# A change to a kernel

A Trainium2 kernel in raw Bass. Each change is traced through the code before it is run; then its result is given, and at the end why.

## The inputs

From the reference program:

~~~python
D_MODEL = 1024
BATCH = 1
SEQ = 256
DEPTH = 2
DEC_BATCH = 8
DEC_SEQ = 1
PAST_LEN = 2048
PAGE_SIZE = 128
GLA_HEADS = 4
GLA_DK = D_MODEL // 2 // GLA_HEADS
GLA_DV = D_MODEL // GLA_HEADS
GLA_RANK = 16
GLA_NORMALIZER = 16.0
GLA_CHUNK = 64
ATT_HEADS = 16
ATT_KV_HEADS = 4
ATT_DH = D_MODEL // ATT_HEADS
IDX_HEADS = 8
IDX_DH = 64
TOPK_MAX = 256
ATT_QBLK = 32
N_BUCKETS = 32
MAX_DISTANCE = 128
N_EXPERTS = 64
TOP_K = 8
N_GROUPS = 8
TOPK_GROUPS = 4
EXPERT_FF = 256
SHARED_FF = 256
ROUTE_SCALE = 2.5
MOE_BLK = 128
EPS = 1e-6
N_GLA_LAYERS = (DEPTH + 1) // 2
N_DSA_LAYERS = DEPTH // 2
kernel_name = 'gla_dsa_moe_hybrid_step'
~~~

The reference program's inputs, by name, type and shape:

~~~text
x_prompt: float32 [1, 256, 1024]
x_sample: float32 [8, 1, 1024]
c_prompt: float32 [1, 1024]
c_sample: float32 [8, 1024]
state_gla: float32 [1, 8, 4, 128, 256]
cache_k: float32 [1, 160, 128, 4, 64]
cache_v: float32 [1, 160, 128, 4, 64]
cache_idx_k: float32 [1, 160, 128, 64]
page_table: int32 [8, 16]
rel_bias: float32 [32, 16]
w_ada: float32 [2, 1024, 6144]
b_ada: float32 [2, 6144]
norm_mix: float32 [2, 1024]
norm_ffn: float32 [2, 1024]
norm_final: float32 [1024]
gla_w_in: float32 [1, 1024, 3088]
gla_w_g2: float32 [1, 16, 512]
gla_b_g2: float32 [1, 512]
gla_gnorm: float32 [1, 256]
gla_w_out: float32 [1, 1024, 1024]
dsa_w_in: float32 [1, 1024, 2120]
dsa_idx_ln_g: float32 [1, 64]
dsa_idx_ln_b: float32 [1, 64]
dsa_w_out: float32 [1, 1024, 1024]
moe_w_router: float32 [2, 1024, 64]
moe_router_bias: float32 [2, 64]
moe_w_gate: float32 [2, 64, 1024, 256]
moe_w_up: float32 [2, 64, 1024, 256]
moe_w_down: float32 [2, 64, 256, 1024]
shared_w_gate: float32 [2, 1024, 256]
shared_w_up: float32 [2, 1024, 256]
shared_w_down: float32 [2, 256, 1024]
~~~

## The kernel

This version passes the check below. Parts that the changes do not touch are left out, as marked.

~~~python
from contextlib import ExitStack
import math
import numpy as np
import concourse.bass as bass
from concourse import mybir
from concourse.bass import IndirectOffsetOnAxis, ds
F32 = mybir.dt.float32
BF16 = mybir.dt.bfloat16
I32 = mybir.dt.int32
U32 = mybir.dt.uint32
ALU = mybir.AluOpType
ACT = mybir.ActivationFunctionType
AX = mybir.AxisListType.X
P = 128
D = 1024
KT = D // P
SEQ, DEC = 256, 8
TOK = SEQ + DEC
TP = 3 * P
TT = 3
GH, GDK, GDV, CH = 4, 128, 256, 64
NE, TOPK, NG, TOPG, FF = 64, 8, 8, 4, 256
CAP = 64
NOV = 34
# ... lines 25 to 112 left out
    row = np.zeros(NDSAI, np.int32)
    for i, shift in enumerate(DIGITS[:-1]):
        row[7 * i:7 * i + 7] = np.arange(1, 8) << shift
    row[70] = 1
    return np.broadcast_to(row, (P, NDSAI)).copy()
VROW = {"mix": 0, "ffn": 16, "final": 32, "gnorm": 40, "bg2": 42, "lng": 46, "lnb": 47}
def build(nc, ins, outs):
    ctx = ExitStack()
    with ctx:
# ... lines 122 to 124 left out
        def S(name):
            if name not in sems:
                sems[name] = ctx.enter_context(nc.semaphore(name))
            return sems[name]
# ... lines 129 to 143 left out
        PS = ctx.enter_context(nc.psum_tensor("PS", [P, 8, 512], F32))
        cst = sb("cst", [P, NCONST])
        K = {k: cst[:, o:o + w] for k, (o, w) in CONST.items()}
        ring = sb("ring", [P, WS, 3, THIRD])
        xT = sb("xT", [P, KT, TOK])
        hT = sb("hT", [P, KT, TP])
        modT2 = sb("modT", [P, 2, 48, 9])
        modA = sb("modA", [P, KT, 9])
        cT = sb("cT", [P, KT, 32])
        vT = sb("vT", [P, 48])
        bT = sb("bT", [P, 96])
        rstd = sb("rstd", [P, TOK])
        mrow = sb("mrow", [P, 3 * 256])
        shT = sb("shT", [P, KT, TOK])
# ... lines 158 to 162 left out
        AW = 17088
        arena = sb("arena", [P, AW])
# ... lines 165 to 182 left out
        pe, dve, act, pool, sp = nc.tensor, nc.vector, nc.scalar, nc.gpsimd, nc.sync
        dv = Chain(dve, "dve_chain")
        ac = Chain(act, "act_chain")
        def bank(i, n=512):
            return PS[:, i, 0:n]
        def bc(ap, axis, n):
            ap = ap.unsqueeze(axis)
            shape = list(ap.shape)
            shape[axis] = n
            return ap.broadcast_to(shape)
# ... lines 193 to 210 left out
        def load_item(item, thirds):
# ... lines 212 to 214 left out
            for t, src in enumerate(thirds):
                dst = ring[:, s, t, :]
                if len(src.shape) == 3:
                    dst = dst.rearrange("p (k n) -> p k n", n=src.shape[2])
                sp.dma_start(dst, src).then_inc(S(f"slot_loaded{s}"), 16)
# ... lines 220 to 249 left out
        after = [(it_sh[0][0] + i) % WS for i in range(1, WS)]
# ... lines 251 to 282 left out
        def act_setup_loads():
# ... lines 284 to 286 left out
            act.dma_start(vrow[32:40, :], ins["norm_final"].rearrange("(k p) -> k p", p=P)).then_inc(S("setup_in"), 16)
# ... lines 288 to 320 left out
        def dve_setup():
# ... lines 322 to 324 left out
            dve.tensor_copy(ptx[0:DEC, :].rearrange("p (n r) -> p n r", r=8), bc(ptr[0:DEC, :], 2, 8)).then_inc(S("page_rep"), 1)
# ... lines 326 to 332 left out
            dv(dve.tensor_scalar(prow[:], PS[:, 1, 160:168], 8.0, K["row"], ALU.mult, ALU.add))
# ... lines 334 to 387 left out
        def act_ada_sum(u, b):
# ... lines 389 to 399 left out
            act.copy(mrow[:, c0:c0 + width // 4], PS[:, b, 0:width // 4]).then_inc(S("mod_rows"), 1)
        def dve_ada_unit(u, b):
# ... lines 402 to 404 left out
            dve.tensor_tensor(modT2[:, l, f0:f0 + 4 * n, :].rearrange("p (g j) c -> p j g c", j=n),
                              PS[:, b, 0:P * n].rearrange("p (j g c) -> p j g c", j=n, g=4)[:, :, :, 0:9],
                              bc(bT[:, 48 * l + f0:48 * l + f0 + 4 * n].rearrange("p (g j) -> p j g", j=n), 3, 9), ALU.add).then_inc(S("mod_T"), 1)
# ... lines 408 to 426 left out
        def act_late_rows(i, b, b2=None):
# ... lines 428 to 430 left out
            act.copy(late_rows(i)[:, 2, :], PS[:, b2 or b + 1, 0:256]).then_inc(S("mod_rows"), 1)
# ... lines 432 to 441 left out
        def dve_late(i, b, c0):
            dve.wait_ge(S("mod_fold"), i + 2)
            dve.tensor_tensor(modT2[:, 1, 6 * i:6 * i + 6, :], PS[:, b, c0:c0 + 96].rearrange("p (k c) -> p k c", c=16)[:, :, 0:9],
                              bc(bT[:, 48 + 6 * i:54 + 6 * i], 2, 9), ALU.add).then_inc(S("mod_T"), 1)
        norm_sq = arena[:, 0:KT * TOK].rearrange("p (k t) -> p k t", k=KT)
        XSQ = [0, 1, 9, 25, 33]
        COLS = [slice(0, P), slice(P, TOK)]
        def act_norm(n, sqbuf, b, between=None):
            if n % 2:
                for k in range(KT):
                    act.wait_ge(S("mix_added"), 8 * ((n - 1) // 2) + k + 1)
                    act.activation(sqbuf[:, k, :], xT[:, k, :], ACT.Square).then_inc(S("x_sq"), 1)
            elif n:
                for h in range(2):
                    for k in range(KT):
                        act.wait_ge(S("ffn_added"), 16 * (n // 2 - 1) + 8 * h + k + 1)
                        act.activation(sqbuf[:, k, COLS[h]], xT[:, k, COLS[h]], ACT.Square).then_inc(S("x_sq"), 1)
                for h in range(2):
                    act.wait_ge(S("x_ms"), n + (n // 2 - 1) + h + 1)
                    act.activation(rstd[:, COLS[h]], PS[:, b + h, COLS[h]], ACT.Sqrt, bias=K["eps"]).then_inc(S("x_rms"), 1)
                return
            else:
                act.wait_ge(S("x_new"), n + 1)
                act.activation(sqbuf[:], xT[:], ACT.Square).then_inc(S("x_sq"), 1)
            if between is not None:
                between()
            act.wait_ge(S("x_ms"), n + n // 2 + 1)
            act.activation(rstd[:], PS[:, b, 0:TOK], ACT.Sqrt, bias=K["eps"]).then_inc(S("x_rms"), 1)
        def pe_norm(n, sqbuf, b):
            if n:
                for h in range(2):
                    for k in range(KT):
                        pe.wait_ge(S("x_sq"), XSQ[n] + 8 * h + max(k, 3 * (1 - h)) + 1)
                        m = pe.matmul(PS[:, b + h, COLS[h]], K["ones1024"], sqbuf[:, k, COLS[h]], start=(k == 0), stop=(k == KT - 1))
                    m.then_inc(S("x_ms"), 1)
                return
            for k in range(KT):
                pe.wait_ge(S("x_sq"), XSQ[n] + (k + 1 if n else 1))
                m = pe.matmul(PS[:, b, 0:TOK], K["ones1024"], sqbuf[:, k, :], start=(k == 0), stop=(k == KT - 1))
            m.then_inc(S("x_ms"), 1)
        def pe_warm(n):
            for _ in range(n):
                pe.matmul(PS[:, 7, 0:256], K["ones1024"], cst[:, 0:256], start=True, stop=True)
# ... lines 485 to 489 left out
        def dve_rms(n):
            if n % 2 == 0 and n:
                for h in range(2):
                    dve.wait_ge(S("x_rms"), n + (n // 2 - 1) + h + 1)
# ... lines 494 to 496 left out
            dve.wait_ge(S("x_rms"), n + n // 2 + 1)
# ... lines 498 to 501 left out
        def dve_mod_scale(l, part):
            modT = modT2[:, l]
            scale = modT[:, 24 * part + 8:24 * part + 16, :]
# ... lines 505 to 529 left out
        def act_shift(n, l, part):
            shift = modT2[:, l, 24 * part:24 * part + 8, :]
            for k in range(KT):
                act.wait_ge(S("h_scaled"), KT * (n - 1) + k + 1)
                act.activation(hT[:, k, 0:SEQ], hT[:, k, 0:SEQ], ACT.Identity, bias=shift[:, k, 0:1]).then_inc(S("h_ready"), 1)
# ... lines 535 to 557 left out
        on = [ring[:, it_gout[0][0], 2, D * T:D * T + D] for T in range(2)] + [hT.rearrange("p k t -> p (k t)")[:, 2 * D:2 * D + GDV]]
# ... lines 559 to 736 left out
        def pe_out_proj(items, src, n):
            for k in range(KT):
# ... lines 739 to 747 left out
                m.then_inc(S("mix_out"), 1)
                if k >= 2:
                    pe_norm_tile(2 * n + 1, k - 2)
                if k % 4 == 3:
                    pe.wait_ge(S("mix_out"), 8 * n + k + 1)
# ... lines 753 to 755 left out
        def dve_out_proj(n):
# ... lines 757 to 760 left out
            for k in range(KT):
                dve.wait_ge(S("mix_out"), 8 * n + k + 1)
# ... lines 763 to 765 left out
        def dve_gla():
# ... lines 767 to 769 left out
            for m_ in range(16):
# ... lines 771 to 777 left out
                if m_ == 5:
# ... lines 779 to 783 left out
                    dve.tensor_tensor(d4, c4, c4[:, :, 31:32].broadcast_to([P, GH * 4, CH]), ALU.subtract).then_inc(S("gla_dve"), 1)
                if m_ == 9:
                    dve.wait_ge(S("exps"), 2)
                    dve.tensor_tensor(d4, c4, c4[:, :, 63:64].broadcast_to([P, GH * 4, CH]), ALU.subtract).then_inc(S("gla_dve"), 1)
# ... lines 788 to 816 left out
            for T in range(2):
                dve.wait_ge(S("gla_pe"), GP["att"] + T + 1)
                dve.scalar_tensor_tensor(out=attS[:, T, :, :], in0=bank(2 + T).rearrange("p (h t) -> p h t", h=GH),
                                         scalar=3e38, in1=bc(K["gmask"], 1, GH), op0=ALU.min, op1=ALU.mult).then_inc(S("gla_dve"), 1)
# ... lines 821 to 879 left out
        def act_gla():
# ... lines 881 to 886 left out
            act.activation(Lg, Lg, ACT.Ln, bias=K["ones"][:, 0:1], scale=1.0).then_inc(S("softplus"), 1)
# ... lines 888 to 890 left out
            act.activation(qe, dL, ACT.Exp, scale=-1 / 16).then_inc(S("exps"), 1)
            act.activation(ke, dL, ACT.Exp, scale=1 / 16).then_inc(S("exps"), 1)
            act.wait_ge(S("gla_dve"), GD["dE"] + 1)
            act.activation(dL, dL, ACT.Exp, scale=1 / 16).then_inc(S("exps"), 1)
            act.activation(cL, cL, ACT.Exp, scale=-1 / 16).then_inc(S("exps"), 1)
# ... lines 896 to 902 left out
            for T in range(TT):
# ... lines 904 to 906 left out
                if T < 2:
# ... lines 908 to 911 left out
                    act.activation(oms[:, 0:GH], oms[:, 0:GH], ACT.Sqrt, bias=K["eps"], scale=1 / GDV).then_inc(S("o_rms"), 1)
                else:
                    act.wait_ge(S("so"), DEC)
                    ac(act.activation(on[2], PS[:, 0, 0:GDV], ACT.Square, accum_out=oms[:, 0:1]))
                    act.activation(oms[:, 0:1], oms[:, 0:1], ACT.Sqrt, bias=K["eps"], scale=1 / GDV).then_inc(S("o_rms"), 1)
# ... lines 917 to 922 left out
        def pool_gla():
# ... lines 924 to 942 left out
            pool.dma_start(outs["gla_p"][0, 0].rearrange("h d v -> d h v"), Sst[1]).then_inc(S("out_pool"), 16)
# ... lines 944 to 946 left out
        def store_state(b):
            pool.wait_ge(S("sstate"), b + 1)
            pool.dma_start(outs["gla_s"][0, b].rearrange("h d v -> d h v"), sbuf[b % NS]).then_inc(S("sstate_out"), 16)
        tk = carver()
        tk.at[0] = KT * TOK
# ... lines 952 to 955 left out
        ysb = [tk(D) for _ in range(2)]
# ... lines 957 to 961 left out
        yw = arena[:, 0:3 * D // 2].bitcast(BF16).rearrange("p (c n) -> p c n", c=3)
        iot = tk(TOK)
        Sel = arena[:, tk.at[0]:tk.at[0] + 1344].bitcast(BF16).rearrange("p (t m n) -> p t m n", t=TT, m=7)
        s_, sel, c1, c2, msk, rep = (tk(TT, NE) for _ in range(6))
        gm = tk(24, 8)
        Mf, Wt = tk(TT, NE), tk(TT, NE)
        gs, rank = tk(24), tk(24)
        top8 = tk(TT, 8)
        wsum = tk(TT)
        Mb = tk(TT, NE, dt=BF16)
        Qall, Rall, Rres = tk(TT, NB), tk(TT, NB), tk(TT, NB)
        MV = tk(NB, TT, 5, dt=BF16)
        QT, RT = tk(TT, P), tk(TT, P)
# ... lines 975 to 983 left out
        mix8 = tk(KT, DEC)
        wv = tk(2)
        eT = arena[:, 0:TP]
        accS = xgT[0].rearrange("p k c -> p (k c)")[0:104, 0:256]
        wr = mrow[:, 0:KT * NE].rearrange("p (k e) -> p k e", k=KT)
        rb = mrow[:, 512:512 + NE]
        hrow_d = [nc.dram_tensor(f"h_rows{l}", (TOK, D), F32, kind="Internal").ap() for l in range(2)]
        PER = dict(route_w=32, logits=1, hrow_T=3, hrow_sb=3, route_exp=1, sh_gu=1, mask=1, place=1,
                   sh_h=1, nch=1, base=1, places=1, QR_T=1, OV=1,
                   over_T=1, sh_silu=1, hrow_out=48, acc=1, lists=7, sel=7, sel_used=7, sh_acc=1)
# ... lines 994 to 996 left out
        def M(l, name):
            return S(f"{name}_{l}")
# ... lines 999 to 1003 left out
        def load_expert(s, e, l, sem):
            for t, src in enumerate(expert_w(l, e)):
                dst = ring[:, s, t, :]
                if t == 2:
                    dst = dst.rearrange("p (k n) -> p k n", k=2)
                sp.dma_start(dst, src).then_inc(sem, 16)
        def sp_router(l):
# ... lines 1011 to 1014 left out
            sp.dma_start(wr, ins["moe_w_router"][l].rearrange("(k p) e -> p k e", p=P)).then_inc(S("route_w"), 16)
            sp.dma_start(rb, ins["moe_router_bias"][l:l + 1, :].broadcast_to([P, NE])).then_inc(S("route_w"), 16)
        def sp_moe(l):
            load_item(it_sh[l], [cols(ins["shared_w_gate"][l], 0), cols(ins["shared_w_up"][l], 0),
                                 ins["shared_w_down"][l].rearrange("(k p) n -> p k n", p=P)])
        def sp_experts_first(l):
            for u in range(WS):
# ... lines 1022 to 1027 stand in the diff
                    s = it_ex[l][u][0]
                    sp.wait_ge(M(l, "y"), i * WS + (u - WS + 1))
                    load_expert(s, i * WS + u, l, S(f"slot_loaded{s}"))
            sp.wait_ge(S("lists"), PER["lists"] * l + 7)
            n2 = sp.value_load(npr[0:1, 0:1], min_val=1, max_val=NOV // 2)
            with sp.Fori(0, n2) as i:
                later = (i + 31) >> 5
# ... lines 1035 to 1038 left out
            sp.wait_ge(M(l, "y"), n2 * 2 + NE)
# ... lines 1040 to 1044 left out
        def pe_route(l):
# ... lines 1046 to 1055 left out
            def turn_h(T):
                n = P if T < 2 else DEC
                for half in range(2):
                    for k in range(4):
                        m = pe.transpose(PS[0:n, 1 + 2 * T + half, k * P:(k + 1) * P], hT[:, 4 * half + k, T * P:T * P + n], K["ident"])
# ... lines 1061 to 1065 left out
            for T in range(TT):
                m = pe.transpose(PS[:, 7, T * NE:(T + 1) * NE], eT[0:NE, T * P:(T + 1) * P], K["ident"][0:NE, 0:NE])
# ... lines 1068 to 1084 left out
            for T in range(TT):
                for T2 in range(T + 1):
                    m = pe.matmul(PS[:, 1, T * NE:(T + 1) * NE], (triB if T2 == T else onesB)[:], Mb[:, T2, :], start=(T2 == 0), stop=(T2 == T))
            for T in range(TT):
# ... lines 1089 to 1199 left out
        def pe_body(l, i, n, h2, u, s, wsem, wval, over):
# ... lines 1201 to 1210 left out
            rows = xgT[0 if over else par]
            for k in range(KT):
                for half in range(2):
                    m = pe.matmul(PS[64 * half:64 * half + 64, 5, 0:256].rearrange("p (g n) -> p g n", g=2), rows[:, k, CAP * b:CAP * b + CAP],
# ... lines 1215 to 1225 left out
            pe.transpose(PS[:, 5, 256:384], hm[b], K["ident"]).then_inc(M(l, "th"), 1)
# ... lines 1227 to 1233 left out
            if not isinstance(n, int) or n >= 1:
                pe.wait_ge(M(l, "ysb"), n)
            for kk in range(2):
                for j in range(2):
                    m = pe.matmul(PS[64 * j:64 * j + 64, 7, :], hTt[b][:, kk * CAP:(kk + 1) * CAP],
                                  ring[:, s, 2, kk * D + 512 * j:kk * D + 512 * j + 512], start=(kk == 0), stop=(kk == 1), skip_group_check=True)
# ... lines 1240 to 1247 left out
        def main_and_overflow(eng, l, body, between=None):
# ... lines 1249 to 1257 left out
            n2 = eng.value_load(npr[0:1, 0:1], min_val=1, max_val=NOV // 2)
            with eng.Fori(0, n2) as i:
                for u in range(2):
                    body(i, i * 2 + (NE + u), i + NE // 2, u, True)
            return n2
        def pe_experts(l):
            def body(i, n, h2, u, over):
                s, first = it_ex[l][u]
                if over:
                    pe_body(l, i, n, h2, u, s, M(l, f"over_loaded{u}"), i * 48 + 48, over)
                else:
                    pe_body(l, i, n, h2, u, s, S(f"slot_loaded{s}"), i * 48 + 48 * first, over)
            pe_turn_half(l, 0, 0, 0, 0)
# ... lines 1271 to 1280 stand in the diff
            for k in range(KT):
                m = pe.transpose(PS[:, k // 4, P * (k % 4):P * (k % 4) + P], ysb[0][:, k * P:(k + 1) * P], K["ident"])
                if k % 4 == 3:
                    m.then_inc(S("acc_T"), 1)
            pe.wait_ge(S("acc_row1"), l + 1)
            for k in range(KT):
                q = slice(32 * (k // 2), 32 * (k // 2) + DEC)
                m = pe.transpose(PS[:, 4 + k // 2, DEC * (k % 2):DEC * (k % 2) + DEC], accS[q, P * (k % 2):P * (k % 2) + P], K["ident"][q, q])
            m.then_inc(S("acc_T"), 1)
            pe.wait_ge(S("acc_row0"), 2 * l + 2)
            for k in range(KT):
                m = pe.transpose(PS[:, 2 + k // 4, P * (k % 4):P * (k % 4) + P], ysb[1][:, k * P:(k + 1) * P], K["ident"])
                if k % 4 == 3:
                    m.then_inc(S("acc_T"), 1)
# ... lines 1295 to 1301 left out
        def dve_route(l):
# ... lines 1303 to 1305 left out
            dve.tensor_tensor_scan(iot, K["ones"].broadcast_to([P, TOK]), K["ones"].broadcast_to([P, TOK]), -1.0, ALU.mult, ALU.add)
            dve.tensor_copy(MV[:, :, :, 0], bc(K["pcol"].broadcast_to([P, TT]), 1, NB))
            for T in range(TT):
# ... lines 1309 to 1315 left out
            dv(dve.reciprocal(s_, s_))
            dv(dve.tensor_tensor(sel, s_, bc(rb, 1, TT), ALU.add))
# ... lines 1318 to 1324 left out
            dv(dve.tensor_tensor(v4(c1), bc(g3, 2, 8), bc(g3, 3, 8), ALU.is_gt))
            dv(dve.tensor_tensor(v4(c2), bc(g3, 2, 8), bc(g3, 3, 8), ALU.is_equal))
            dv(dve.tensor_tensor(c2, c2, bc(K["gtri"], 1, TT), ALU.mult))
# ... lines 1328 to 1330 left out
            dv(dve.tensor_tensor(f(msk).rearrange("p (g h) -> p g h", h=8), f(sel).rearrange("p (g h) -> p g h", h=8), bc(rank, 2, 8), ALU.add))
            for T in range(TT):
                ins_ = dve.max(top8[:, T, :], msk[:, T, :])
            dv(ins_)
            for T in range(TT):
# ... lines 1336 to 1340 left out
            dv(dve.reciprocal(wsum, wsum))
# ... lines 1342 to 1403 left out
        def dve_rows(l, par, m, j):
            q = slice(512 * j, 512 * j + 512)
            if j == 0:
                dve.wait_ge(M(l, "ysb"), m * 2 + 2)
# ... lines 1408 to 1410 left out
            dve.tensor_scalar(yw[:, 0, q], ysb[par][:, q], wv[:, par:par + 1], None, ALU.mult).then_inc(part, 1)
            dve.wait_ge(part, m * 6 + (3 * j + 1))
            dve.scalar_tensor_tensor(out=ysb[par][:, q], in0=ysb[par][:, q], scalar=wv[:, par:par + 1], in1=yw[:, 0, q], op0=ALU.mult, op1=ALU.subtract).then_inc(part, 1)
            dve.wait_ge(part, m * 6 + (3 * j + 2))
            dve.tensor_copy(yw[:, 1, q], ysb[par][:, q]).then_inc(part, 1)
            dve.wait_ge(part, m * 6 + (3 * j + 3))
            dve.tensor_tensor(yw[:, 2, q], ysb[par][:, q], yw[:, 1, q], ALU.subtract).then_inc(M(l, "split"), 1)
        def dve_experts(l):
            def body(i, n, h2, u, over):
                b = u % 2
                par = 1 if over else u // 2
                last = None if b or isinstance(h2, int) and h2 == 0 else h2 - 1
                if last is not None:
                    dve_rows(l, 1 if over else 1 - par, last, 0)
                dve.wait_ge(M(l, "sg"), n + 1)
                dve.tensor_tensor(hm[b], sg[b], PS[:, 5, P:2 * P], ALU.mult).then_inc(M(l, "hm"), 1)
                if b == 0:
                    if over:
                        dve_rows(l, 1, last, 1)
                    if not isinstance(h2, int) or h2 >= 2:
                        wait_alone(dve, M(l, "added"), h2 if over else h2 - 1)
                    dve.tensor_copy(wv[:, par:par + 1], LW[:, ds(h2, 1), 1])
                    dve.tensor_scalar(OH[par], iot, LW[:, ds(h2, 1), 0], None, ALU.is_equal).then_inc(M(l, "oh"), 1)
                    if last is not None and not over:
                        dve_rows(l, 1 - par, last, 1)
                if over and b == 1:
                    dve.wait_ge(M(l, "tx"), h2 * 2 + 4)
                    dve.tensor_copy(xgT[0][:, 4:8, :].rearrange("p k c -> p (k c)"), bank(6)).then_inc(M(l, "xgT"), 1)
                if isinstance(n, int):
                    if n in LIST_IN:
                        dve_list(l, LIST_IN[n])
                        if LIST_IN[n] not in (3, 6):
                            dve_sel(l, LIST_IN[n] + 1)
                    elif n == 3:
                        dve_over(l)
                        dve_sel(l, 4)
            n2 = main_and_overflow(dve, l, body)
            dve.tensor_scalar(OHw, iot, LW[:, ds(n2 + (NE // 2 - 1), 1), 0], LW[:, ds(n2 + (NE // 2 - 1), 1), 1], ALU.is_equal, ALU.mult).then_inc(S("oh_last"), 1)
            return n2
        def dve_combine(l, n2):
            dve.wait_ge(S("acc"), 3 * l + 1)
            dve.tensor_copy(accS, PS[0:104, 4, 0:256]).then_inc(S("acc_row1"), 1)
            turned = lambda T, k: PS[:, 2 * T + k // 4, P * (k % 4):P * (k % 4) + P]
            for k in range(KT):
                if k % 4 == 0:
                    dve.wait_ge(S("acc_T"), 5 * l + (k // 4 + 1))
                dve.scalar_tensor_tensor(out=xT[:, k, 0:P], in0=turned(0, k), scalar=modT2[:, l, 40 + k, 0:1], in1=xT[:, k, 0:P],
                                         op0=ALU.mult, op1=ALU.add).then_inc(S("ffn_added"), 1)
            dve.wait_ge(S("acc_T"), 5 * l + 3)
            for j in range(4):
                ins_ = dve.tensor_tensor(mix8[:, 2 * j:2 * j + 2, :], PS[:, 4 + j, 0:2 * DEC].rearrange("p (k t) -> p k t", t=DEC),
                                         modT2[:, l, 40 + 2 * j:42 + 2 * j, 1:9], ALU.mult)
            dv(ins_)
            dve.tensor_tensor(xT[:, :, SEQ:TOK], xT[:, :, SEQ:TOK], mix8, ALU.add)
            for k in range(KT):
                if k % 4 == 0:
                    dve.wait_ge(S("acc_T"), 5 * l + (k // 4 + 4))
                dve.scalar_tensor_tensor(out=xT[:, k, P:SEQ], in0=turned(1, k), scalar=modT2[:, l, 40 + k, 0:1],
                                         in1=xT[:, k, P:SEQ], op0=ALU.mult, op1=ALU.add).then_inc(S("ffn_added"), 1)
            dve.wait_ge(M(l, "gathered0"), (NE // 4 + 1) * 16)
            dve.wait_ge(M(l, "gathered1"), n2 * 16 + (NE // 4 + 1) * 16)
            dve.wait_ge(S("ffn_added"), 2 * KT * (l + 1))
            dve.sem_inc(S("x_new"), 1)
        def act_combine(l):
            act.wait_ge(S("acc"), 3 * l + 2)
            act.copy(ysb[0].rearrange("p (b n) -> p b n", b=2), PS[:, 0:2, :]).then_inc(S("acc_row0"), 1)
            act.wait_ge(S("acc"), 3 * l + 3)
            act.copy(ysb[1].rearrange("p (b n) -> p b n", b=2), PS[:, 2:4, :]).then_inc(S("acc_row0"), 1)
        def act_route(l):
            act.copy(eT[0:NE, TOK:TP], hT[0:NE, 0, TOK:TP])
            route_pe(act, l, "logits")
            act.activation(eT[0:NE, 0:TOK], PS[0:NE, 7, 192:192 + TOK], ACT.Exp, scale=-1.0).then_inc(S("route_exp"), 1)
            for T in range(TT):
                n = P if T < 2 else DEC
                route_pe(act, l, f"hrow_T{T}")
                act.copy(hrow[0:n, T, :], PS[0:n, 1 + 2 * T:3 + 2 * T, :].rearrange("p b n -> p (b n)")).then_inc(S("hrow_sb"), 1)
# ... lines 1487 to 1494 left out
        def act_experts(l):
            def body(i, n, h2, u, over):
# ... lines 1497 to 1502 left out
                act.copy(hTt[b], PS[:, 5, 256:384]).then_inc(M(l, "hT"), 1)
# ... lines 1504 to 1511 left out
                act.copy(ysb[par][q, 512:D], PS[CAP:P, 7, :]).then_inc(M(l, "ysb"), 1)
                if turns and not over:
                    evict_half(h2 + 1, into, 1)
            def evict_half(m, into, half):
                act.wait_ge(M(l, "tx"), m * 2 + (half + 1))
                act.copy(xgT[into][:, 4 * half:4 * half + 4, :].rearrange("p k c -> p (k c)"), bank(6)).then_inc(M(l, "xgT"), 1)
# ... lines 1518 to 1520 left out
        def pool_experts(l):
# ... lines 1522 to 1536 left out
            n2 = main_and_overflow(pool, l, body, all_lists)
            wait_alone(pool, M(l, "y"), n2 * 2 + NE)
        bias_d = nc.dram_tensor("bias_rows", (AH, 384), F32, kind="Internal").ap()
        ohb = arena[:, 12480:12864]
        relb = arena[:, 12864:12880]
        brw = arena[0:AH, 12880:12880 + 384]
        def act_bias_loads():
            act.dma_start(ohb[0:32, :], ins["onehot"]).then_inc(S("bias_in"), 16)
            act.dma_start(relb[0:32, :], ins["rel_bias"]).then_inc(S("bias_in"), 16)
        def pe_bias():
            pe.wait_ge(S("bias_in"), 32)
            pe.wait_ge(S("setup_taken"), 2)
            pe.matmul(PS[0:AH, 6, 0:384], relb[0:32, :], ohb[0:32, :], start=True, stop=True).then_inc(S("bias_mm"), 1)
# ... lines 1550 to 1616 left out
        KTs = [X3[:, 514 * i:514 * i + 514].rearrange("p (q n) -> p q n", q=2) for i in range(4)]
        DC = {k: mrow[:, o:o + w] for k, (o, w) in DSAC.items()}
        digs = mrow[:, NDSAC:NDSAC + NDSAI].bitcast(I32)
        slot_flat = lambda s: ring[:, s, :, :].rearrange("p t n -> p (t n)")
        raw = [slot_flat(hold_raw[0])[:, 2048 * u:2048 * u + 2048].rearrange("p (s n) -> p s n", s=2) for u in range(3)] + [raw6]
        Kg = slot_flat(hold_k[0])[:, 0:4096].rearrange("p (h b n) -> p h b n", h=2, b=DEC)
        Vg = slot_flat(hold_v[0])[:, 0:4096].rearrange("p (h b n) -> p h b n", h=2, b=DEC)
# ... lines 1624 to 1632 stand in the diff
            eng.wait_ge(S("dsa_dve"), DVE_STEP[name])
        def sp_dsa():
            s, n = it_dsa[0]
            src = w_dsa[:, 1536:2120].rearrange("(k p) n -> p k n", p=P)
            for k0, k1 in ((0, 3), (3, 6), (6, 8)):
                sp.dma_start(wide_a(s)[:, k0:k1, :], src[:, k0:k1, :]).then_inc(S(f"slot_loaded{s}"), 16)
# ... lines 1639 to 1646 left out
            sp.dma_start(mrow[:, 0:NDSAC], ins["dsac"]).then_inc(S("dsa_in"), 16)
            sp.dma_start(digs, ins["dsai"]).then_inc(S("dsa_in"), 16)
            for g in range(4):
                sp.dma_start(relb4[32 * g:32 * g + 32, :], ins["rel_bias"]).then_inc(S("dsa_in"), 16)
            sp_ada(1, [4])
            sp.wait_ge(S("bias_out"), 16)
            pe_at(sp, "chunk")
# ... lines 1654 to 1660 left out
        def pool_keys():
            rows = ins["cache_idx_k"][0].rearrange("a (r t) d -> (a r) (t d)", t=16)
            pool.wait_ge(S("setup_taken"), 2)
            for b in range(DEC):
                if b == 6:
                    pool.wait_ge(S("x_new"), 3)
                pool.indirect_dma_start(out=raw[b // 2][:, b % 2, :], out_offset=None, in_=rows,
                                        in_offset=IndirectOffsetOnAxis(ap=prow[:, b:b + 1], axis=0)).then_inc(S("keys_in"), 16)
        def pool_rows():
            rows = [ins[n][0].rearrange("a t h d -> (a t) (h d)") for n in ("cache_k", "cache_v")]
            dve_at(pool, "idx")
            for dst, src, name, hold in ((Kg, rows[0], "kg_in", hold_k), (Vg, rows[1], "vg_in", hold_v)):
                pool.wait_ge(S(f"slot_used{hold[0]}"), hold[1])
                for h in range(2):
                    for b in range(DEC):
                        pool.indirect_dma_start(out=dst[:, h, b, :], out_offset=None, in_=src,
# ... lines 1677 to 1711 left out
        def pe_dsa():
            pe_warm(7)
            for j in range(5):
                pe_tile(j)
                if j == 1:
                    pe.matmul(PS[:, 5, 0:TOK], K["blk64"], kiT, start=True, stop=True).then_inc(S("dsa_pe"), 1)
                elif j == 2:
                    dve_at(pe, "ki_sq")
                    pe.matmul(PS[:, 5, 0:TOK], K["blk64"], dsq, start=True, stop=True).then_inc(S("dsa_pe"), 1)
# ... lines 1721 to 1723 left out
            m.then_inc(S("dsa_pe"), 1)
# ... lines 1725 to 1731 left out
            m.then_inc(S("dsa_pe"), 1)
            dve_at(pe, "wi_sb")
            pe.wait_ge(S("dsa_in"), 16 * 6)
            for T in range(2):
                pe.transpose(PS[:, 4, 8 * T:8 * T + 8], wiT[0:IH, T * P:(T + 1) * P], K["ident"][0:IH, 0:IH])
            pe.matmul(PS[:, 4, 16:24], DC["e8"][0:IH, :], wiT[0:IH, SEQ:TOK], start=True, stop=True).then_inc(S("dsa_pe"), 1)
# ... lines 1738 to 1770 left out
            m.then_inc(S("dsa_pe"), 1)
# ... lines 1772 to 1780 left out
            m.then_inc(S("dsa_pe"), 1)
# ... lines 1782 to 1790 left out
            pe.matmul(PS[:, 0, 2:3], K["m16"], gteq[:, 0:1], start=True, stop=True).then_inc(S("dsa_pe"), 1)
# ... lines 1792 to 1801 left out
            m.then_inc(S("dsa_pe"), 1)
            def logits(it):
# ... lines 1804 to 1807 left out
                for g in range(4):
                    dst = PS[:, g // 2, 256 * (g % 2):256 * (g % 2) + 2 * P] if T else PS[:, it % 2, P * g:P * g + P]
# ... lines 1810 to 1851 left out
            pe.transpose(PS[0:DEC, 6, 128:192], kiT[0:64, SEQ:TOK], K["ident"][0:64, 0:64]).then_inc(S("dsa_pe"), 1)
            for it in range(2, 11):
                if it < 8:
                    logits(it)
                if it == 2:
                    pe.wait_ge(S("tok_rows"), 1)
# ... lines 1858 to 1867 left out
            m.then_inc(S("dsa_pe"), 1)
# ... lines 1869 to 1894 left out
            pe.matmul(PS[:, 0, 255:257], K["m16"], selm, start=False, stop=True, skip_group_check=True).then_inc(S("dsa_pe"), 1)
# ... lines 1896 to 1902 left out
            m.then_inc(S("dsa_pe"), 1)
            pe.matmul(PS[0:DEC, 3, 0:P], selfP, K["ident"], start=True, stop=True).then_inc(S("dsa_pe"), 1)
# ... lines 1905 to 1914 left out
            m.then_inc(S("dsa_pe"), 1)
# ... lines 1916 to 1921 left out
            m.then_inc(S("dsa_pe"), 1)
            pe.wait_ge(S("mix_in"), 2)
            pe_out_proj(it_dout, oT, 1)
        def dve_dsa():
# ... lines 1926 to 1931 left out
            dve.tensor_tensor(dsq, kiT, kiT, ALU.mult).then_inc(S("dsa_dve"), 1)
# ... lines 1933 to 1938 left out
            dve.tensor_scalar(kiT, kiT, vT[:, 46:47], vT[:, 47:48], ALU.mult, ALU.add).then_inc(S("dsa_dve"), 1)
            dve_at(dve, "ki_ln")
            pe_at(dve, "wi")
            dve.tensor_scalar(wiT[0:IH, :], PS[0:IH, 4, 0:TOK], IH ** -0.5, None, ALU.mult).then_inc(S("dsa_dve"), 1)
            dve.wait_ge(S("dsa_in"), 16 * 6)
# ... lines 1944 to 1949 left out
            ins_.then_inc(S("dsa_dve"), 1)
# ... lines 1951 to 1953 left out
            dve.sem_inc(S("dsa_dve"), 1)
# ... lines 1955 to 1995 left out
            dve.sem_inc(S("dsa_dve"), 1)
# ... lines 1997 to 2017 left out
            dve.tensor_scalar(eq_, Sc, ubitsf, None, ALU.is_equal, ALU.add, accum_out=gteq[:, 1:2]).then_inc(S("dsa_dve"), 1)
# ... lines 2019 to 2042 left out
            dve.sem_inc(S("dsa_dve"), 1)
# ... lines 2044 to 2052 left out
            for b in range(DEC):
                for h in range(2):
                    ins_ = dve.tensor_scalar(X3[:, 2048 + P * (8 * h + b):2048 + P * (8 * h + b) + P], PS[:, b, 130 * h:130 * h + P], DC["kslot"][:, h:h + 1], None, ALU.is_le, ALU.add, accum_out=pos[:, h, b:b + 1])
                if b == 3:
                    ins_.then_inc(S("dsa_dve"), 1)
# ... lines 2058 to 2060 left out
            dve.sem_inc(S("dsa_dve"), 1)
# ... lines 2062 to 2074 left out
            def normed(it):
# ... lines 2076 to 2079 left out
                dve.tensor_tensor(a, a, bc(rs[it % 2], 2, n), ALU.mult).then_inc(S("probs"), 1)
# ... lines 2081 to 2088 left out
            dve.tensor_tensor(OHt.rearrange("p h b n -> p (h b) n"), GE[:, :, 0:32], GE[:, :, 1:33], ALU.subtract).then_inc(S("dsa_dve"), 1)
            dve.tensor_tensor(RB.rearrange("p g (b h) -> p (g b) h", h=AH), bc(relb4, 1, 16), bc(DC["rbmask"], 2, AH), ALU.mult)
            dv(dve.memset(Qs, 0.0))
            for Pq in range(2):
                for r in range(2):
                    q = slice(64 * r, 64 * r + 64)
                    dst = Qs[q, Pq, :].rearrange("p (b x) -> p b x", x=144)[:, :, (2 * Pq + r) * 4:(2 * Pq + r) * 4 + 4]
                    ins_ = dve.tensor_copy(dst, qT[q, 4 * Pq:4 * Pq + 4, SEQ:TOK].rearrange("p g b -> p b g"))
            ins_.then_inc(S("dsa_dve"), 1)
# ... lines 2098 to 2100 left out
            dve.tensor_scalar(mxn[:, 3:4], mxn[:, 0:1], -(DH ** -0.5), None, ALU.mult).then_inc(S("dsa_dve"), 1)
# ... lines 2102 to 2104 left out
            dve.tensor_scalar(selfP, K["expt"], Sx[:, 256:257], None, ALU.mult).then_inc(S("dsa_dve"), 1)
            pe_at(dve, "pn")
            dve.tensor_copy(Pn[0:DEC, :], PS[0:DEC, 3, 0:P]).then_inc(S("dsa_dve"), 1)
            pe_at(dve, "so_done")
            for kv in range(KVH):
                dst = Osel.rearrange("p (b c d) -> p b c d", b=2, c=2)[:, :, 0]
# ... lines 2111 to 2116 left out
            dve.tensor_copy(copies[:, :, 1], copies[:, :, 0]).then_inc(S("dsa_dve"), 1)
# ... lines 2118 to 2122 left out
        def act_dsa():
            def evict(j):
                dst = [kiT] + [qiT[:, i] for i in range(4)] + [qT[:, i] for i in range(4)] + [kT[:, 0], kT[:, 1]] + [qT[:, i] for i in range(4, 8)] + [vTt[:, 0], vTt[:, 1]]
                act.wait_ge(S("dproj"), j + 1)
                act.copy(dst[j], PS[:, tile_bank(j), 0:TOK]).then_inc(S("dproj_act"), 1)
            for j in range(1, 5):
                evict(j)
                if j == 2:
                    pe_at(act, "ki_var")
                    act.activation(lrs, PS[:, 5, 0:TOK], ACT.Sqrt, bias=K["eps"]).then_inc(S("ki_rms"), 1)
            def key_relu(c):
                act.activation(Rl.rearrange("p (g r t) -> p t g r", r=8, t=16)[:, 4 * c:4 * c + 4], bank(c).rearrange("p (t g r) -> p t g r", t=4, r=8),
                               ACT.Relu, scale=IDH ** -0.5).then_inc(S("krelu"), 1)
            def relu(h):
# ... lines 2137 to 2139 left out
                act.activation(rl[h % 2], PS[:, h % 4, 0:384], ACT.Relu, scale=IDH ** -0.5).then_inc(S("relu"), 1)
            for h in range(4):
                relu(h)
            for c in range(4):
# ... lines 2144 to 2149 left out
                for u in (0, 1):
                    act.copy(KTc[c % 2][:, u, :], bank(4 + u)).then_inc(S("keys_act"), 1)
# ... lines 2152 to 2156 left out
            pe_at(act, "self")
            act.activation(rself, PS[:, 4, 0:1], ACT.Relu, scale=IDH ** -0.5).then_inc(S("krelu"), 1)
            def exps(it):
                n = P * (it // 4 + 1)
                act.wait_ge(S("nmax"), it + 1)
                for g in range(4):
                    a = A2[it % 3][:, g, 0:n]
                    ins_ = act.activation(a, a, ACT.Exp, bias=nm[it % 2][:, g:g + 1], accum_out=rs[it % 2][:, g:g + 1])
# ... lines 2165 to 2173 left out
            pe_at(act, "kv_T")
            act.copy(ktk, PS[:, 4, :].rearrange("p (t n) -> p t n", t=2))
            act.copy(vtk, PS[:, 5, :].rearrange("p (t n) -> p t n", t=2))
            act.copy(kitk, PS[:, 6, 0:P].rearrange("p (t n) -> p t n", t=2))
            act.copy(k8[0:DEC, :], PS[0:DEC, 7, 0:256])
            act.copy(v8[0:DEC, :], PS[0:DEC, 7, 256:512])
            act.copy(ki8[0:DEC, :], PS[0:DEC, 6, 128:192]).then_inc(S("tok_rows"), 1)
            tokv = lambda t: t[0, 0].rearrange("(t p) h d -> p t (h d)", p=P)
            kv_out = ((tokv(outs["k_p"]), ktk), (tokv(outs["v_p"]), vtk), (outs["ki_p"][0, 0].rearrange("(t p) d -> p t d", p=P), kitk),
                             (outs["k_s"][0, :, 0].rearrange("b h d -> b (h d)"), k8[0:DEC, :]), (outs["v_s"][0, :, 0].rearrange("b h d -> b (h d)"), v8[0:DEC, :]),
                      (outs["ki_s"][0, :, 0], ki8[0:DEC, :]))
            def probs_out(it):
# ... lines 2186 to 2189 left out
                act.copy(PTs[it % 2][:, 0:T + 1].rearrange("p s g t -> p s (g t)"), PS[:, 4 + 2 * (it % 2):5 + 2 * (it % 2) + T, :]).then_inc(S("p_T_sb"), 1)
            def mixed_out(T):
                act.wait_ge(S("pv"), 4 * T + 4)
                act.copy(oT[:, :, T * P:(T + 1) * P], PS[:, 2:4, :].rearrange("p b (f t) -> p (b f) t", t=P)).then_inc(S("att_o_sb"), 1)
            act.wait_ge(S("tok_rows"), 1)
            for it in range(2, 10):
# ... lines 2196 to 2200 left out
                if it in (3, 4, 5):
                    for dst, src in kv_out[2 * it - 6:2 * it - 4]:
                        act.dma_start(dst, src).then_inc(S("kv_out"), 16)
            act_late_rows(6, 0, 4)
            mixed_out(1)
            pe_at(act, "ohb")
            act.copy(OHb.rearrange("p h g n -> p (h g n)"), bank(1)).then_inc(S("ohb_sb"), 1)
            for b in range(DEC):
                act.wait_ge(S("krow_T"), b + 1)
                if b >= 4:
                    act.wait_ge(S("klogit"), b - 3)
                act.copy(KTs[b % 4][:, :, 0:256], bank(4 + (b + 1) % 4).rearrange("p (q n) -> p q n", q=2))
                act.copy(KTs[b % 4][:, :, 256], kT[:, :, SEQ + b]).then_inc(S("krow_sb"), 1)
            dve_at(act, "snmax")
            act.activation(Sx[:, 0:257], PS[:, 0, 0:257], ACT.Exp, bias=mxn[:, 3:4], scale=DH ** -0.5, accum_out=mxn[:, 1:2]).then_inc(S("sexp"), 1)
# ... lines 2216 to 2255 stand in the diff
        def _(sp_):
            sp_setup()
            sp_ada(0, range(2))
            sp_ada_head()
            sp_gla()
            sp_router(0)
# ... lines 2262 to 2275 left out
        def _(pe_):
# ... lines 2277 to 2280 left out
            pe_norm(0, norm_sq, 3)
# ... lines 2282 to 2285 left out
            pe_ada_turn(0, 2)
            pe_gla()
            pe_route(0)
            pe_experts(0)
            pe_combine(0)
            pe_norm(2, norm_sq, 0)
# ... lines 2292 to 2300 stand in the diff
            dve.sem_inc(S("setup_taken"), 1)
            dve.sem_inc(S("x_new"), 1)
            dve_bias()
            dve_rms_all(0)
            dve_ada_unit(0, 2)
            dve.wait_ge(S("mod_T"), 1)
            dve_mod_scale(0, 0)
            dve_modulate(0, 0)
            dve_gla()
            dve_out_proj(0)
            dve_norm(1, 0, 1, 0)
            dve_route(0)
            dve_combine(0, dve_experts(0))
            dve_norm(2, 1, 0, 0)
            dve_dsa()
# ... lines 2316 to 2323 stand in the diff
            act_norm(0, norm_sq, 3)
            act_ada_sum(0, 0)
            act_gla()
            act_norm(1, norm_sq, 1)
            act_shift(1, 0, 1)
            act_route(0)
            act_experts(0)
            act_combine(0)
            act_norm(2, norm_sq, 0)
            act_shift(2, 1, 0)
            act_dsa()
            act_norm(3, norm_sq, 1)
            act_shift(3, 1, 1)
# ... lines 2337 to 2344 stand in the diff
            pool_bias()
            pool_gla()
            pool.wait_ge(S("out_pool"), 16)
            pool_experts(0)
            pool_keys()
            pool_rows()
            pool_experts(1)
_INS = ["x_prompt", "x_sample", "c_prompt", "c_sample", "state_gla", "cache_k", "cache_v", "cache_idx_k", "page_table",
        "rel_bias", "w_ada", "b_ada", "norm_mix", "norm_ffn", "norm_final", "gla_w_in", "gla_w_g2", "gla_b_g2",
        "gla_gnorm", "gla_w_out", "dsa_w_in", "dsa_idx_ln_g", "dsa_idx_ln_b", "dsa_w_out", "moe_w_router",
        "moe_router_bias", "moe_w_gate", "moe_w_up", "moe_w_down", "shared_w_gate", "shared_w_up", "shared_w_down"]
_OUTS = [("y_p", (1, SEQ, D)), ("y_s", (DEC, 1, D)), ("gla_p", (1, 1, GH, GDK, GDV)), ("gla_s", (1, DEC, GH, GDK, GDV)),
         ("k_p", (1, 1, SEQ, KVH, DH)), ("v_p", (1, 1, SEQ, KVH, DH)), ("ki_p", (1, 1, SEQ, IDH)),
         ("k_s", (1, DEC, 1, KVH, DH)), ("v_s", (1, DEC, 1, KVH, DH)), ("ki_s", (1, DEC, 1, IDH))]
def kernel(**inputs):
# ... lines 2360 to 2364 left out
    arrays, ins, outs = {}, {}, {}
    for name in _INS:
        a = _np.ascontiguousarray(inputs[name])
        arrays[f"in_{name}"] = a
        ins[name] = nc.dram_tensor(f"in_{name}", a.shape, _mybir.dt.from_np(a.dtype), kind="ExternalInput").ap()
    arrays["in_consts"] = constants()
    ins["consts"] = nc.dram_tensor("in_consts", (P, NCONST), F32, kind="ExternalInput").ap()
    arrays["in_dsac"] = dsa_constants()
    ins["dsac"] = nc.dram_tensor("in_dsac", (P, NDSAC), F32, kind="ExternalInput").ap()
    arrays["in_dsai"] = dsa_digits()
    ins["dsai"] = nc.dram_tensor("in_dsai", (P, NDSAI), I32, kind="ExternalInput").ap()
    arrays["in_onehot"] = distance_onehot()
    ins["onehot"] = nc.dram_tensor("in_onehot", (32, 384), F32, kind="ExternalInput").ap()
    for name, shape in _OUTS:
        outs[name] = nc.dram_tensor(f"out_{name}", shape, F32, kind="ExternalOutput").ap()
    build(nc, ins, outs)
    r = _run(nc, [arrays], core_ids=[0])
    return tuple(r.results[0][f"out_{name}"] for name, _ in _OUTS)
~~~

## The check

Each version is built for the chip and then run in the instruction-level simulator with its race detector on. The run must end, and the outputs must be finite and agree with the reference within bounds. A version can fail by a data race, a semaphore race, a deadlock, NaN or inf, wrong values, a read of memory that it has not written, or a refusal by the build. The simulator fills memory that was never written with NaN and refuses most reads of bytes that still belong to an earlier tile.

## Change 1, to the kernel above

~~~diff
--- before.py
+++ after.py
@@ -1022,6 +1022,8 @@
                 s, n = it_ex[l][u]
                 sp.wait_ge(S(f"slot_used{s}"), prior[it_ex[l][u]])
                 load_expert(s, u, l, S(f"slot_loaded{s}"))
+                if l and u == 2:
+                    sp_final_weight()
         def sp_experts(l):
             with sp.Fori(1, NE // WS) as i:
                 for u in range(WS):
@@ -1271,10 +1273,14 @@
             pe_turn_half(l, 0, 0, 0, 1)
             n2 = main_and_overflow(pe, l, body, lambda: pe_bank6(l, WS * apart))
             pe.wait_ge(M(l, "xgT"), n2 * 2 + (NE + 2))
+            if l:
+                pe_gates()
             wait_alone(pe, M(l, "ysb"), n2 * 2 + NE)
             pe.wait_ge(S("oh_last"), l + 1)
             pe_add(OHw, [ysb[1]], (4,)).then_inc(S("acc"), 1)
             pe_add(OHw, [ysb[1]], (0, 1)).then_inc(S("acc"), 1)
+            if l:
+                pe_final_rows(0)
             pe_add(OHw, [ysb[1]], (2, 3)).then_inc(S("acc"), 1)
         def pe_combine(l):
             pe.wait_ge(S("acc_row0"), 2 * l + 1)
@@ -1624,9 +1630,10 @@
         def steps(*names):
             return {n: i + 1 for i, n in enumerate(names)}
         PE_STEP = steps("ki_mean", "ki_var", "wi", "qi_both", "w_turn", "self", "chunk", "prefix", "picked", "kv_T",
-                        "ohb", "slogit", "p_turn", "pn", "so_done", "osel_T", "rows0", "rows1", "rows2")
+                        "ohb", "slogit", "p_turn", "pn", "so_done", "osel_T", "gates", "t8", "xr0", "ms8", "xr1", "rows8")
         DVE_STEP = steps("ki_sq", "ki_ln", "wi_sb", "Qidx", "B", "S", "gteq", "oh", "four_picked", "idx", "oht", "Qs", "snmax", "sprob",
-                         "pn_sb", "osel", "final0", "final1", "row1")
+                         "pn_sb", "osel", "x8", "gated0", "x0", "fin8", "x1", "out0", "out1")
+        ACT_STEP = {n: i + 2 for i, n in enumerate(("gate_sb", "sq8", "rms8", "rms0", "row8", "rms1"))}
         def pe_at(eng, name):
             eng.wait_ge(S("dsa_pe"), PE_STEP[name])
         def dve_at(eng, name):
@@ -2216,40 +2223,96 @@
             pe_at(act, "p_turn")
             act.copy(PT.rearrange("p h c -> p (h c)"), PS[:, 2, 0:256]).then_inc(S("pt_sb"), 1)
             act.wait_ge(S("kv_out"), 96)
-        fin = arena[:, 2112:2112 + KT * TOK].rearrange("p (k t) -> p k t", k=KT)
-        orow = [arena[:, 4400 + D * i:4400 + D * (i + 1)] for i in range(3)]
-        def dve_final():
-            for h in range(2):
-                dve.wait_ge(S("x_rms"), 6 + h)
-                dv(dve.reciprocal(rstd[:, COLS[h]], rstd[:, COLS[h]]))
-                for k in range(KT):
-                    ins_ = dve.scalar_tensor_tensor(out=fin[:, k, COLS[h]], in0=xT[:, k, COLS[h]], scalar=vT[:, 32 + k:33 + k], in1=rstd[:, COLS[h]], op0=ALU.mult, op1=ALU.mult)
-                ins_.then_inc(S("dsa_dve"), 1)
-            dve.wait_ge(S("dsa_pe"), PE_STEP["rows1"])
-            dve.tensor_copy(orow[1], PS[:, 4:6, :].rearrange("p b n -> p (b n)")).then_inc(S("dsa_dve"), 1)
+        wrow = shT.rearrange("p k t -> p (k t)")[:, 0:D]
+        grow = ysb[0]
+        xnew = [arena[:, D * i:D * i + D] for i in range(2)]
+        row8 = arena[0:DEC, 2112:2112 + D]
+        orow = [arena[:, 5216 + D * i:5216 + D * i + D] for i in range(2)]
+        x8 = xT[:, :, SEQ:TOK]
+        sq8 = arena[:, 3136:3136 + 64].rearrange("p (k t) -> p k t", t=DEC)
+        fin8 = arena[:, 2048:2048 + 64].rearrange("p (k t) -> p k t", t=DEC)
+        r8, r0 = rstd[:, 0:DEC], [rstd[:, DEC + i:DEC + i + 1] for i in range(2)]
+        gate8 = modT2[:, 1, 40:48, 1:9]
+        def sp_final_weight():
+            sp.wait_ge(S("mix_out"), 16)
+            sp.dma_start(wrow, ins["norm_final"].rearrange("(o n) -> o n", o=1).broadcast_to([P, D])).then_inc(S("dsa_in"), 16)
+        def pe_gates():
+            for k in range(KT):
+                m = pe.matmul(PS[:, 5 + k // 4, P * (k % 4):P * (k % 4) + P], modT2[:, 1, 40 + k, 0:1].broadcast_to([P, P]), K["ident"], start=True, stop=True)
+            m.then_inc(S("dsa_pe"), 1)
+        def pe_old_rows(T, b):
+            for k in range(KT):
+                m = pe.transpose(PS[:, b + k // 4, P * (k % 4):P * (k % 4) + P], xT[:, k, T * P:(T + 1) * P], K["ident"])
+            m.then_inc(S("dsa_pe"), 1)
+        def pe_final_rows(T):
+            if T == 0:
+                pe.wait_ge(S("acc_row1"), 2)
+                for o in range(2):
+                    m = pe.transpose(PS[:, 7, P * o:P * o + 104], accS[:, P * o:P * o + P], K["ident"][0:104, 0:104])
+                m.then_inc(S("dsa_pe"), 1)
+                pe.wait_ge(S("tok_rows"), ACT_STEP["gate_sb"])
+                pe_old_rows(0, 5)
+                return
+            pe.wait_ge(S("tok_rows"), ACT_STEP["sq8"])
+            for k in range(KT):
+                m = pe.matmul(PS[:, 4, 0:DEC], K["ones1024"], sq8[:, k, :], start=(k == 0), stop=(k == KT - 1))
+            m.then_inc(S("dsa_pe"), 1)
+            dve_at(pe, "gated0")
+            pe_old_rows(1, 0)
+            dve_at(pe, "fin8")
+            for k in range(KT):
+                m = pe.transpose(PS[0:DEC, 5 + k // 4, P * (k % 4):P * (k % 4) + P], fin8[:, k, :], K["ident"])
+            m.then_inc(S("dsa_pe"), 1)
+        def dve_final(n2):
+            dve.wait_ge(S("acc"), 4)
+            dve.tensor_copy(accS, PS[0:104, 4, 0:256]).then_inc(S("acc_row1"), 1)
+            pe_at(dve, "t8")
+            dv(dve.tensor_tensor(mix8.rearrange("p (j o) t -> p o j t", o=2), PS[:, 7, 0:2 * P].rearrange("p (o j t) -> p o j t", o=2, j=4)[:, :, :, 0:DEC],
+                                 gate8.rearrange("p (j o) t -> p o j t", o=2), ALU.mult))
+            dve.tensor_tensor(x8, x8, mix8, ALU.add).then_inc(S("dsa_dve"), 1)
+            dve.wait_ge(S("acc"), 5)
+            dve.wait_ge(S("tok_rows"), ACT_STEP["gate_sb"])
+            rows = lambda b: PS[:, b:b + 2, :].rearrange("p b n -> p (b n)")
+            dve.tensor_tensor(xnew[0], rows(0), grow, ALU.mult).then_inc(S("dsa_dve"), 1)
+            dve_at(dve, "gated0")
+            pe_at(dve, "xr0")
+            dve.tensor_tensor(xnew[0], xnew[0], rows(5), ALU.add).then_inc(S("dsa_dve"), 1)
+            dve.wait_ge(S("tok_rows"), ACT_STEP["rms8"])
+            dv(dve.reciprocal(r8, r8))
+            dv(dve.tensor_tensor(fin8, x8, bc(r8, 1, KT), ALU.mult))
+            dve.tensor_tensor(fin8, fin8, bc(vT[:, 32:40], 2, DEC), ALU.mult).then_inc(S("dsa_dve"), 1)
+            dve.wait_ge(S("acc"), 6)
+            dv(dve.tensor_tensor(xnew[1], rows(2), grow, ALU.mult))
+            pe_at(dve, "xr1")
+            dve.tensor_tensor(xnew[1], xnew[1], rows(0), ALU.add).then_inc(S("dsa_dve"), 1)
+            dve.wait_ge(M(1, "gathered0"), (NE // 4 + 1) * 16)
+            dve.wait_ge(M(1, "gathered1"), n2 * 16 + (NE // 4 + 1) * 16)
+            dve.wait_ge(S("dsa_in"), 16 * 7)
+            for T in range(2):
+                dve.wait_ge(S("tok_rows"), ACT_STEP[f"rms{T}"])
+                dv(dve.reciprocal(r0[T], r0[T]))
+                dve.scalar_tensor_tensor(out=orow[T], in0=xnew[T], scalar=r0[T], in1=wrow, op0=ALU.mult, op1=ALU.mult).then_inc(S("dsa_dve"), 1)
         def act_final():
-            for T in (0, 2):
-                n = P if T < 2 else DEC
-                act.wait_ge(S("dsa_pe"), PE_STEP[f"rows{T}"])
-                act.copy(orow[T][0:n, :], PS[0:n, 2 + 2 * T:4 + 2 * T, :].rearrange("p b n -> p (b n)")).then_inc(S("tok_rows"), 1)
-        def pe_final():
-            pe_warm(6)
-            for T in range(TT):
-                n = P if T < 2 else DEC
-                if T < 2:
-                    pe.wait_ge(S("dsa_dve"), DVE_STEP[f"final{T}"])
-                for k in range(KT):
-                    m = pe.transpose(PS[0:n, 2 + 2 * T + k // 4, (k % 4) * P:(k % 4 + 1) * P], fin[:, k, T * P:T * P + n], K["ident"])
-                m.then_inc(S("dsa_pe"), 1)
+            pe_at(act, "gates")
+            act.copy(grow, PS[:, 5:7, :].rearrange("p b n -> p (b n)")).then_inc(S("tok_rows"), 1)
+            dve_at(act, "x8")
+            act.activation(sq8, x8, ACT.Square).then_inc(S("tok_rows"), 1)
+            pe_at(act, "ms8")
+            act.activation(r8, PS[:, 4, 0:DEC], ACT.Sqrt, bias=K["eps"]).then_inc(S("tok_rows"), 1)
+            for T in range(2):
+                dve_at(act, f"x{T}")
+                ac(act.activation(orow[1], xnew[T], ACT.Square, accum_out=r0[T]))
+                act.activation(r0[T], r0[T], ACT.Sqrt, bias=K["eps"], scale=1 / D).then_inc(S("tok_rows"), 1)
+                if T == 0:
+                    pe_at(act, "rows8")
+                    act.copy(row8, PS[0:DEC, 5:7, :].rearrange("p b n -> p (b n)")).then_inc(S("tok_rows"), 1)
         def sp_final():
-            for T in range(TT):
-                n = P if T < 2 else DEC
-                if T == 1:
-                    sp.wait_ge(S("dsa_dve"), DVE_STEP["row1"])
-                else:
-                    sp.wait_ge(S("tok_rows"), 2 + T // 2)
-                dst = outs["y_p"][0, T * P:(T + 1) * P, :] if T < 2 else outs["y_s"][:, 0, :]
-                sp.dma_start(dst, orow[T][0:n, :]).then_inc(S("y_out"), 16)
+            dve_at(sp, "out0")
+            sp.dma_start(outs["y_p"][0, 0:P, :], orow[0]).then_inc(S("y_out"), 16)
+            sp.wait_ge(S("tok_rows"), ACT_STEP["row8"])
+            sp.dma_start(outs["y_s"][:, 0, :], row8).then_inc(S("y_out"), 16)
+            dve_at(sp, "out1")
+            sp.dma_start(outs["y_p"][0, P:2 * P, :], orow[1]).then_inc(S("y_out"), 16)
             sp.wait_ge(S("y_out"), 48)
             sp.wait_ge(S("kv_out"), 96)
         @block.sync
@@ -2292,9 +2355,7 @@
             pe_dsa()
             pe_route(1)
             pe_experts(1)
-            pe_combine(1)
-            pe_norm(4, norm_sq, 0)
-            pe_final()
+            pe_final_rows(1)
         @block.vector
         def _(dve_):
             dve_setup()
@@ -2316,8 +2377,7 @@
             dve_out_proj(1)
             dve_norm(3, 1, 1, 0)
             dve_route(1)
-            dve_combine(1, dve_experts(1))
-            dve_final()
+            dve_final(dve_experts(1))
         @block.scalar
         def _(act_):
             act_setup()
@@ -2337,8 +2397,6 @@
             act_late_rows(7, 5)
             act_route(1)
             act_experts(1)
-            act_combine(1)
-            act_norm(4, norm_sq, 0)
             act_final()
         @block.gpsimd
         def _(pool_):
~~~

### Trace

1. Diff inventory.
- `sp_experts_first`: for l = 1, u = 2, `sp_final_weight()` adds one DMA into `wrow` (`shT`), on `dsa_in`.
- `pe_experts`: for l = 1 adds `pe_gates()` (banks 5, 6) and `pe_final_rows(0)` (bank 7, then banks 5, 6) between the `acc` groups.
- Step tables: PE gains six names, DVE seven, and ACT counts `tok_rows` from 2.
- New buffers: `xnew` at arena 0:2048, `fin8` 2048:2112, `row8` 2112:3136, `sq8` 3136:3200, `orow` 5216:7264, `grow = ysb[0]`.
- `dve_final(n2)`, `act_final` and `sp_final` are rewritten.
- `pe_combine`, `dve_combine`, `act_combine` and norm 4 go for layer 1, with their waits on `acc_T`, `acc_row0`, `ffn_added`, `x_sq`, `x_ms` and `x_rms`.

2. Step numbers. `osel_T` is PE step 16. PE then increments gates 17, t8 18, xr0 19, ms8 20, xr1 21, rows8 22, in code order. DVE follows `osel` = 16 with x8 17, gated0 18, x0 19, fin8 20, x1 21, out0 22, out1 23. ACT enters with `tok_rows` = 1, then gate_sb 2, sq8 3, rms8 4, rms0 5, row8 6, rms1 7. All three tables match the code.

3. `dsa_in` meets old waits at 96 and a new one at 112. The visible DMAs are `dsac`, `digs` and four `relb4` loads, which make six. Could the seventh help satisfy a 96 wait? It is issued after `sp.wait_ge(S("mix_out"), 16)`, the last output projection of `pe_dsa`, which follows PE's own 96 wait and the DVE chain containing the other. The printed waits are ordered. The other users of `shT` are left out; the `mix_out` gate fits a buffer consumed by that projection.

4. `pe_gates` writes banks 5 and 6. Bank 6 has been evicted by `pe.wait_ge(M(l, "xgT"), n2 * 2 + (NE + 2))`. Bank 5's last readers are the DVE `hm` product and the ACT `hTt` copy, both feeding earlier PE instructions. Stationary data of 128 copies of a gate column against identity gives g[n] on every row. Each matmul starts and stops its own group, so clearing bits in the bank harms nothing.

5. ACT copies the gates into `ysb[0]`. For overflow, `par = 1`; main pair 31 also has par 1, so pair 30 is the last user of `ysb[0]`. Its `dve_rows` ran before PE added those rows, and PE matmuls complete in program order, so `gates` covers it.

6. t8. `accS` is 104 rows by 256. PE writes columns 128·o + 32·j + t, and DVE reads t in 0:8, the last at 128 + 103. Feature tile k = 2j + o agrees with the removed transposes. Could rows 8 to 31 hold NaN? `turn_h(1)` writes bank 4 on all 128 partitions and 512 columns in layer 1, so the gaps were written with finite values. Bank 7 is free after the `ysb` wait.

7. Bank reuse afterwards.
- xr0 into 5, 6 waits for gate_sb.
- ms8 into bank 4 follows `acc_row1` = 2, the DVE copy out.
- xr1 into 0, 1 waits gated0, the last read of the layer sums there.
- rows8 into 5, 6 waits fin8 = 20, beyond x0 = 19, so DVE has read xr0.
- DVE reads 2, 3 only after `acc` = 6.
No PSUM overlap is left open.

8. Deadlock. DVE x0 needs xr0, which PE issues before `(2, 3)`. PE ms8 needs ACT sq8, which needs x8. DVE fin8 needs rms8. ACT rms0 needs x0; row8 needs rows8, which needs fin8. DVE reaches `tok_rows` 5 only after x1. The chain is acyclic.

9. Arithmetic. `r8` is the root of the mean through `ones1024`; `r0` uses `scale=1 / D`, both with eps, then a reciprocal. Chains and `dve_at(dve, "gated0")` separate same-engine dependent pairs. Every two-input DVE operation has one PSUM operand at most. `y_out` still totals 48.

10. Arena writes. `xnew` covers `yw` (0:1536); PE's reads of it end before `acc` = 5. `row8` is written after rows8, past PE's read of `accS`. Another region is `orow`, 5216:7264. Which engine writes it first? ACT, in `ac(act.activation(orow[1], xnew[T], ACT.Square, accum_out=r0[T]))`, at T = 0, whose last waits are for `ms8` and `x0`. That uses 6240:7264 as scratch long before DVE's `out0`.

11. What can still be live there? PE's `pe_add(OHw, [ysb[1]], (2, 3))` is issued after xr0, but PE issues ms8 later still and ACT has waited for it, so `OHw` and `ysb[1]` are finished with. The pool's gathers are the other candidate. Counts: `gathered0` reaches 17·16 and `gathered1` reaches (n2 + 17)·16, giving 34 + n2 gathers. `xgT` reaches 66 + 2·n2, two per turned pair, giving 33 + n2 consumed. Pair 32 is on slot 0, so slot 0's 17 are all used and one gather on slot 1 is never consumed.

12. Who waits for that last gather? Only `dve.wait_ge(M(1, "gathered1"), n2 * 16 + (NE // 4 + 1) * 16)`. In `dve_final` it stands after the x0 and x1 increments, directly before the `orow` loop. ACT's Square for T = 0 waits x0, and for T = 1 waits x1; neither carries the gather's completion. The Trainium skill's DMA page says that only the full completion count shows the data landed, so elapsed time closes nothing.

13. Does `orow[1]` share bytes with the slot 1 gather buffer? The carver lines 952 to 955, before `ysb`, are left out, so this cannot be proved. The carver starts at 2112. `orow` is a pair of D columns ending at 7264; 7264 − 2112 = 5152 = 2048 + 2048 + 1056, room for two transposed-row buffers, two gathered-row buffers and 1056 more columns, with `ysb` next. The waits placed just before DVE's `orow` writes fit that reading, and would protect DVE but not ACT. If `orow[1]` instead met `ysb[1]` or `OHw`, ACT's wait for ms8 covers PE's last add, so that gap would not exist. Only wholly dead bytes make it safe.

14. Weighing. Banks, counts, layout of the rows and the wait graph close. The riskiest access is ACT's scratch write to `orow[1]`, ahead of the only wait for the last `gathered1` count. A data race there is the most likely failure; it rests on unseen offsets, so a pass remains possible.

Verdict before the run: it fails with a data race (chance of passing: 36 in 100).

### Result

The version passed the check.

## Why change 1 passed

A near version failed with a data race:

~~~text
PsumBankConflict: PSUM bank conflict (core 0): PE WRITE(PS) and the earlier PE WRITE(PS) both use PSUM bank 7, partitions 0-31, and nothing orders them: the earlier instruction is PE instruction #7062 and engine PE is only synchronized with PE instructions through #7058. PSUM collision: two Tensor Engine matmuls from different row tiles (stationary operands at SBUF partitions 0 and 32, tiling mode 32x128) write the same PSUM bank quadrant (partitions 0-127 and 0-127) without ordering. The PE array runs different row tiles of one tiling mode concurrently; on trn2 this is NRT error 1004 (PSUM_COLLISION) at 4 or more fp32 columns per matmul and silently wrong sums at 1-2 columns.
[cut]
~~~

From that version to this one:

~~~diff
--- before.py
+++ after.py
@@ -2248,7 +2248,6 @@
             if T == 0:
                 pe.wait_ge(S("acc_row1"), 2)
-                for k in range(KT):
-                    q = slice(32 * (k // 2), 32 * (k // 2) + DEC)
-                    m = pe.transpose(PS[:, 7, DEC * k:DEC * k + DEC], accS[q, P * (k % 2):P * (k % 2) + P], K["ident"][q, q])
+                for o in range(2):
+                    m = pe.transpose(PS[:, 7, P * o:P * o + 104], accS[:, P * o:P * o + P], K["ident"][0:104, 0:104])
                 m.then_inc(S("dsa_pe"), 1)
                 pe.wait_ge(S("tok_rows"), ACT_STEP["gate_sb"])
@@ -2269,5 +2268,6 @@
             dve.tensor_copy(accS, PS[0:104, 4, 0:256]).then_inc(S("acc_row1"), 1)
             pe_at(dve, "t8")
-            dv(dve.tensor_tensor(mix8, PS[:, 7, 0:KT * DEC].rearrange("p (k t) -> p k t", t=DEC), gate8, ALU.mult))
+            dv(dve.tensor_tensor(mix8.rearrange("p (j o) t -> p o j t", o=2), PS[:, 7, 0:2 * P].rearrange("p (o j t) -> p o j t", o=2, j=4)[:, :, :, 0:DEC],
+                                 gate8.rearrange("p (j o) t -> p o j t", o=2), ALU.mult))
             dve.tensor_tensor(x8, x8, mix8, ALU.add).then_inc(S("dsa_dve"), 1)
             dve.wait_ge(S("acc"), 5)
@@ -2286,4 +2286,6 @@
             pe_at(dve, "xr1")
             dve.tensor_tensor(xnew[1], xnew[1], rows(0), ALU.add).then_inc(S("dsa_dve"), 1)
+            dve.wait_ge(M(1, "gathered0"), (NE // 4 + 1) * 16)
+            dve.wait_ge(M(1, "gathered1"), n2 * 16 + (NE // 4 + 1) * 16)
             dve.wait_ge(S("dsa_in"), 16 * 7)
             for T in range(2):
@@ -2291,6 +2293,4 @@
                 dv(dve.reciprocal(r0[T], r0[T]))
                 dve.scalar_tensor_tensor(out=orow[T], in0=xnew[T], scalar=r0[T], in1=wrow, op0=ALU.mult, op1=ALU.mult).then_inc(S("dsa_dve"), 1)
-            dve.wait_ge(M(1, "gathered0"), (NE // 4 + 1) * 16)
-            dve.wait_ge(M(1, "gathered1"), n2 * 16 + (NE // 4 + 1) * 16)
         def act_final():
             pe_at(act, "gates")
~~~

The weak place is the turning of `accS`, whose decode sums lie in row groups 32·j, into one PSUM bank. The line that keeps it right is `accS[:, P * o:P * o + P], K["ident"][0:104, 0:104]`. Both transposes start at partition 0 and contract 104 rows, so neither is confined to a 32-row tile. They write columns 0:104 and 128:232 of bank 7 from the same row position.

The near version sliced `accS[q, ...]` with `q` starting at 0, 32, 64 and 96, all into bank 7. Its message names one such pair: stationary operands at partitions 0 and 32, mode 32x128, bank 7, PE #7062 against PE synchronized only through #7058. The rule comes from the message and the PSUM page of the Trainium skill, which agree: different row tiles of one tiling mode may not write the same PSUM bank quadrant at the same time, and software must order them.

DVE's product changed with it: `"p (o j t) -> p o j t"` takes column 128·o + 32·j + t for feature tile k = 2j + o, matching `gate8`.

The removed layer 1 call to `pe_combine` used the same slices, but `PS[:, 4 + k // 2, ...]` gave each row group its own bank, 4 to 7. On a chip, neither version was run.

The trace in hindsight. Step 6 examined these transposes for layout, NaN and bank reuse, but never asked which PE row tile each uses. Step 7 then ended "No PSUM overlap is left open" without testing PE against PE. The printed start partition 0 with 104 rows would have closed that; the removed `q` slices, spread over banks 4 to 7, showed why it mattered.

The forecast came from step 13, which took the slot 1 gather as lying under `orow[1]`, though its sum fixes no order of the buffers. In the order it lists, from 2112, two transposed buffers end at 4160 and the gathered rows at 5184 and 6208. Slot 1 then meets `orow[0]`, 5216:6240, and stops before `orow[1]` starts at 6240. With all 1056 other columns ahead of the gathered rows, slot 1 would be 6240:7264, which is `orow[1]` exactly; more than 32 of them ahead would be enough to meet it. The sum gave a possibility, yet was ranked as the likely failure.

The race detector reported no race on ACT's scratch write in this version. The other counts recheck.

To carry over. When transposes of partition slices are packed into one PSUM bank, check each operand's start partition and row count: slices in different row tiles of one tiling mode that write the same bank quadrant need separate banks or quadrants, or an ordering, while transposes from one row tile may share the bank.
